# A change to a kernel

A Trainium2 kernel in Tile. Each change is traced through the code before it is run; then its result is given, and at the end why.

## The inputs

From the reference program:

~~~python
D_MODEL = 1024
BATCH = 1
SEQ = 512
DEPTH = 1
HEAD_DIM = 64
WIN_Q_HEADS = 8
WIN_KV_HEADS = 2
WIN_HALF = 128
DIL_SLOTS = 8
DIL_PAIRS = ((128, 1), (512, 4), (2048, 16))
N_DIL = len(DIL_PAIRS)
ROT_DIM = HEAD_DIM // 4
ROPE_THETA = 500000.0
MEM_LEN = 256
X_HEADS = 4
X_HEAD_DIM = D_MODEL // X_HEADS
D_FF = 2816
CONV_WIDTH = 3
WIN_WIDTH = WIN_Q_HEADS * HEAD_DIM
DIL_WIDTH = DIL_SLOTS * HEAD_DIM
MIX_WIDTH = WIN_WIDTH + DIL_WIDTH
A_Q = WIN_WIDTH
A_KV = WIN_KV_HEADS * HEAD_DIM
B_QKV = N_DIL * DIL_WIDTH
IN_WIDTH = A_Q + 2 * A_KV + 3 * B_QKV
SPLITS = (A_Q, A_Q + A_KV, A_Q + 2 * A_KV, A_Q + 2 * A_KV + B_QKV, A_Q + 2 * A_KV + 2 * B_QKV)
DEEPNORM_ALPHA = (2 * DEPTH) ** 0.25
DEEPNORM_BETA = (8 * DEPTH) ** -0.25
LN_EPS = 1e-5
NEG_INF = -1e30
POS_OFFSET_MAX = 4096
kernel_name = 'hymba_window_dilated_deepnorm_encoder'
~~~

The reference program's inputs, by name, type and shape:

~~~text
x: float32 [1, 512, 1024]
mem: float32 [1, 256, 1024]
positions: int32 [1, 512]
ln_in_g: float32 [1024]
ln_in_b: float32 [1024]
w_in: float32 [1, 1024, 5376]
attn_sink: float32 [1, 8]
g_win: float32 [1, 512]
g_dil: float32 [1, 512]
w_mix_out: float32 [1, 1024, 1024]
ln1_g: float32 [1, 1024]
ln1_b: float32 [1, 1024]
mem_ln_g: float32 [1, 1024]
mem_ln_b: float32 [1, 1024]
w_xq: float32 [1, 1024, 1024]
w_xk: float32 [1, 1024, 1024]
w_xv: float32 [1, 1024, 1024]
w_xo: float32 [1, 1024, 1024]
ln2_g: float32 [1, 1024]
ln2_b: float32 [1, 1024]
w_gate: float32 [1, 1024, 2816]
w_up: float32 [1, 1024, 2816]
conv_w: float32 [1, 3, 2816]
conv_b: float32 [1, 2816]
w_down: float32 [1, 2816, 1024]
ln3_g: float32 [1, 1024]
ln3_b: float32 [1, 1024]
~~~

## The kernel

This version passes the check below. Parts that the changes do not touch are left out, as marked.

~~~python
from contextlib import ExitStack
import numpy as np
import concourse.bass as bass
import concourse.tile as tile
from concourse import mybir
from concourse._compat import with_exitstack
F32 = mybir.dt.float32
F32R = mybir.dt.float32r
I32 = mybir.dt.int32
AF = mybir.ActivationFunctionType
ALU = mybir.AluOpType
PSUM = bass.MemoryType.PSUM
DRAM = bass.MemoryType.DRAM
P = 128
D = 1024
S = 512
NB = S // P
KD = D // P
MEM = 256
HD = 64
DFF = 2816
NF = DFF // P
ALPHA = 2.0 ** 0.25
EPS = 1e-5
NEG = -1e30
MAGIC = 12582912.0
TWO_PI = 6.283185307179586
# ... lines 28 to 30 left out
HALF_PI = 1.5707963267948966
PI_IN = 3.1415925
QA, KA, VA, QB, KB, VB = 0, 512, 640, 768, 2304, 3840
INV_FREQ = [
    1.0,
    0.1939227432012558,
    0.03760603070259094,
    0.007292664609849453,
    0.0014142135623842478,
    0.00027424818836152554,
    5.3182957344688475e-05,
    1.0313385246263351e-05,
]
MEM_AT = (2, 0)
WARM = (4, 10)
CI, CF, CS, CMA, CM1, CM3 = 0, 128, 129, 130, 514, 770
CW = 898
def constants():
    c = np.zeros((P, CW), np.float32)
    i = np.arange(P)[:, None]
    j = np.arange(384)[None, :]
    c[:, CI : CI + P] = np.eye(P)
    c[:, CMA : CMA + 384] = np.where(np.abs(j - 128 - i) <= 128, 0.0, NEG)
    c[:, CM1 : CM1 + 256] = np.where(np.abs(j[:, :256] - 64 - i) <= 64, 0.0, NEG)
    c[:, CM3 : CM3 + 128] = np.where(j[:, :128] % 4 == i % 4, 0.0, NEG)
    d = np.arange(P) % HD
    c[:, CF] = np.where(d < 16, np.array(INV_FREQ, np.float32)[d % 8], 0.0)
    c[:, CS] = np.where(d < 8, -1.0, 1.0)
    return c
@with_exitstack
def hymba_layer(ctx: ExitStack, tc: tile.TileContext, A, cst_d, out):
    nc = tc.nc
    X = mybir.AxisListType.X
    def pool(name, bufs=1, side="left", space=None):
        kw = {} if space is None else {"space": space}
        if space is None:
            kw["side"] = side
        return tc.tile_pool(name=name, bufs=bufs, **kw)
    cpool = ctx.enter_context(pool("const", side="right"))
    wpool = ctx.enter_context(pool("weights", side="right"))
    spool = ctx.enter_context(pool("small", bufs=3, side="right"))
    xpool = ctx.enter_context(pool("x2k", side="right"))
    spool.tile([P, 32], F32, tag="sfill", bufs=1, name="sfill")
    dpool = ctx.enter_context(tc.tile_pool(name="scratch", bufs=1, space=DRAM))
    cst = cpool.tile([P, CW], F32, name="cst")
    nc.scalar.dma_start(cst[:, 0:CMA], cst_d[:, 0:CMA])
    ident = cst[:, CI : CI + P]
    mhalf = cpool.tile([P, 1], F32, name="mhalf")
    nc.vector.memset(mhalf, -0.5)
    ones = cpool.tile([P, 2], F32, name="ones")
    nc.vector.memset(ones, 1.0)
    halfpi = cpool.tile([P, 1], F32, name="halfpi")
    nc.vector.memset(halfpi, HALF_PI)
    def halves(t):
        return [t[:, i * 512 : (i + 1) * 512] for i in range(2)]
    def gb_tiles(g, b):
        out = []
        for v in (g, b):
            t = wpool.tile([P, D], F32, tag="gb", bufs=2, name="gb")
            nc.sync.dma_start(t, v.partition_broadcast(P))
            out.append(halves(t))
        return out
    def power(out_, in_):
        nc.gpsimd.tensor_tensor(out_, in_, mhalf, ALU.pow)
    def moments(st):
        mv = spool.tile([P, 2], F32, tag="mv", name="mv")
        nc.vector.bn_aggr(mv, st)
        ve = spool.tile([P, 1], F32, tag="ve", name="ve")
        nc.vector.tensor_scalar_add(ve, mv[:, 1:2], EPS)
        rs = spool.tile([P, 1], F32, tag="rs", name="rs")
        power(rs, ve)
        return mv, rs
    def normalise(t, st, gt, bt):
        mv, rs = moments(st)
        th = halves(t)
        for i in range(2):
            nc.vector.scalar_tensor_tensor(th[i], th[i], mv[:, 0:1], gt[i], ALU.subtract, ALU.mult)
        for i in range(2):
            nc.vector.scalar_tensor_tensor(th[i], th[i], rs, bt[i], ALU.mult, ALU.add)
    def layer_norm(t, gt, bt):
        st = spool.tile([P, 2, 6], F32, tag="st", name="st")
        for i in range(2):
            nc.vector.bn_stats(st[:, i, :], t[:, i * 512 : (i + 1) * 512])
        normalise(t, st, gt, bt)
    def split(raw, shape, hp, htag, hb, lp, ltag, lb, eng=None):
        hi = hp.tile(shape, F32R, tag=htag, bufs=hb, name="hi")
        nc.scalar.copy(hi, raw)
        lo = lp.tile(shape, F32R, tag=ltag, bufs=lb, name="lo")
        (eng or nc.vector).tensor_tensor(lo, raw, hi.bitcast(F32), ALU.subtract)
        return hi, lo
    def wsplit(raw, shape, eng=None):
        return split(raw, shape, wpool, "hi", 6, wpool, "lo", 6, eng)
    def w_cols(w, c0, eng=None):
        raw = wpool.tile([P, KD, P], F32, tag="raw", bufs=3, name="raw")
        nc.sync.dma_start(raw, w.rearrange("(k p) f -> p k f", p=P)[:, :, c0 : c0 + P])
        return wsplit(raw, [P, KD, P], eng)
    def w_rows(w, k0, nk, c0, n, eng=None):
        raw = wpool.tile([P, nk, n], F32, tag="raw", bufs=3, name="raw")
        nc.sync.dma_start(
            raw, w[k0 * P : (k0 + nk) * P, c0 : c0 + n].rearrange("(k p) f -> p k f", p=P)
        )
        return wsplit(raw, [P, nk, n], eng)
    pe = {"pin": False}
    def on_pe(ins):
        if pe["pin"]:
            pe["pin"] = False
            tc.keep_in_program_order(ins)
    def pin():
        pe["pin"] = True
    def mm(o, l, r, first, last):
        on_pe(nc.tensor.matmul(o, l, r, start=first, stop=last))
    def gemm_fm(ps, wt, T, c0, n):
        whi, wlo = wt
        thi, tlo = T
        for k in range(KD):
            mm(ps, whi[:, k, :], thi[:, k, c0 : c0 + n], k == 0, False)
            mm(ps, whi[:, k, :], tlo[:, k, c0 : c0 + n], False, False)
            mm(ps, wlo[:, k, :], thi[:, k, c0 : c0 + n], False, k == KD - 1)
    def load_tm(w, c0, eng=None):
        return [w_rows(w, 2 * i, 2, c0, 512, eng) for i in range(KD // 2)]
    def gemm_tm(ps, wts, T, sel, k0=0, k1=KD):
        thi, tlo = T
        for k in range(k0, k1):
            whi, wlo = (t[:, k % 2, :] for t in wts[k // 2])
            mm(ps, sel(thi, k), whi, k == 0, False)
            mm(ps, sel(thi, k), wlo, False, False)
            mm(ps, sel(tlo, k), whi, False, k == KD - 1)
    def blk(b):
        return lambda t, k: t[:, k, b * P : (b + 1) * P]
    gs = ExitStack()
    gpool = gs.enter_context(pool("acc", space=PSUM))
    def ps_tile(tag, bufs, shape=None):
        return gpool.tile(shape or [P, 512], F32, tag=tag, bufs=bufs, name=tag)
    def g_tile():
        return ps_tile("g", 2)
    def s_tile():
        return ps_tile("s", 2, [P, 2, 512])
    def to_T(t, T, b):
        ps = s_tile()
        for i in range(KD):
            f = i % 4 * P
            on_pe(nc.tensor.transpose(ps[:, i // 4, f : f + P], t[:, i * P : (i + 1) * P], ident))
        for i in range(2):
            k = slice(4 * i, 4 * i + 4)
            src = ps[:, i, :].rearrange("p (k t) -> p k t", k=4)
            hi = T[0][:, k, b * P : (b + 1) * P]
            nc.scalar.copy(hi, src)
            nc.vector.tensor_tensor(T[1][:, k, b * P : (b + 1) * P], src, hi.bitcast(F32), ALU.subtract)
    mid = ExitStack()
    tpool = mid.enter_context(pool("tT"))
    mkv = mid.enter_context(pool("mkv"))
    def T_pair(n=S):
        return (
            tpool.tile([P, KD, n], F32R, tag="Thi", name="Thi"),
            tpool.tile([P, KD, n], F32R, tag="Tlo", name="Tlo"),
        )
# ... lines 187 to 191 left out
    gp = vs.enter_context(pool("dil", side="right"))
    w_in = A["w_in"][0]
    x2 = A["x"].rearrange("o s d -> (o s) d")
    oA, oB, oW = (p1.tile([P, NB, S], F32, name=n) for n in ("oA", "oB", "oW"))
    h = [(oA, oB)[b // 2][:, 2 * (b % 2) : 2 * (b % 2) + 2, :].rearrange("p a f -> p (a f)") for b in range(NB)]
    h_dram = dpool.tile([S, D], F32, name="h_dram")
    def load_x(b):
        nc.sync.dma_start(h[b], x2[b * P : (b + 1) * P, :])
    zs = mkv.tile([P, 4, S], F32, tag="km", name="zs")
    ones_t = zs[:, 0, 0:P]
    nc.vector.memset(ones_t, 1.0)
    brow = wpool.tile([1, D], F32, tag="gb", bufs=2, name="brow")
    nc.sync.dma_start(brow, A["ln_in_b"].partition_broadcast(1))
    gin = wpool.tile([P, D], F32, tag="gb", bufs=2, name="gin")
    gt = halves(gin)
    sbt = s_tile()
    bt = [sbt[:, n, :] for n in range(2)]
    wv0 = []
    def v_raw(i):
        src = w_in[2 * i * P : (2 * i + 2) * P, VB : VB + 512].rearrange("(k p) f -> p k f", p=P)
        if i < 3:
            raw = [wpool.tile([P, 2, 512], F32, tag="raw", bufs=3, name="raw")]
            nc.sync.dma_start(raw[0], src)
        else:
            raw = [xpool.tile([P, 1, 512], F32, tag="x", bufs=12, name="raw") for _ in range(2)]
            for k in range(2):
                nc.sync.dma_start(raw[k], src[:, k : k + 1, :])
        wv0.append([raw, [wpool.tile([P, 2, 512], F32R, tag=n, bufs=6, name=n) for n in ("hi", "lo")]])
    def v_parts(i):
        raw, (hi, lo) = wv0[i]
        n = 2 // len(raw)
        return [(r, hi[:, j * n : (j + 1) * n, :], lo[:, j * n : (j + 1) * n, :]) for j, r in enumerate(raw)]
    def v_hi(i):
        for raw, hi, _ in v_parts(i):
            nc.scalar.copy(hi, raw)
    def v_lo(i):
        for raw, hi, lo in v_parts(i):
            nc.vector.tensor_tensor(lo, raw, hi.bitcast(F32), ALU.subtract)
    load_x(0)
    nc.sync.dma_start(gin, A["ln_in_g"].partition_broadcast(P))
    v_raw(0)
    load_x(1)
    for i in range(1, 4):
        v_raw(i)
    load_x(2)
    load_x(3)
    nc.sync.dma_start(cst[:, CMA:], cst_d[:, CMA:])
    snk = cpool.tile([P, 8], F32, name="snk")
    nc.sync.dma_start(snk, A["attn_sink"].partition_broadcast(P)[:, 0, :])
    nsnk = cpool.tile([P, 8], F32, name="nsnk")
    cpool.tile([P, 40], F32, name="cfill")
    nc.vector.tensor_scalar_mul(nsnk, snk, -1.0)
    gwc, gdc = (p1.tile([P, 32], F32, name=n)[:, 0:NB] for n in ("gwc", "gdc"))
    gw4 = A["g_win"][0].rearrange("(s j d) -> s d j", s=2, d=HD)
    for i in range(2):
        nc.scalar.dma_start(gwc[i * HD : (i + 1) * HD, :], gw4[i])
    nc.scalar.dma_start(gdc, A["g_dil"][0].rearrange("(c p) -> p c", p=P))
    stT = p1.tile([P, 4, NB, 8], F32, name="stT")
    dnW = p1.tile([P, NB, 8], F32, name="dnW")
    hT = T_pair()
    vt = mkv.tile([P, NB, 512], F32, tag="vm", name="vt")
    LN = {}
    def stats(b):
        st = spool.tile([P, 2, 6], F32, tag="st", name="st")
        for i in range(2):
            nc.vector.bn_stats(st[:, i, :], h[b][:, i * 512 : (i + 1) * 512])
        mv, LN["rs", b] = moments(st)
        LN["mu", b] = mv[:, 0:1]
    def sums(b, part):
        junk = zs[:, 2:4, :].rearrange("p a f -> p (a f)")
        sm = spool.tile([P, 1], F32, tag="dn", name="sm")
        if part == 0:
            nc.scalar.activation(junk, h[b], AF.Copy, accum_out=sm)
            LN["sum", b] = sm
        else:
            nc.scalar.activation(junk, h[b], AF.Square, bias=LN["nm", b], accum_out=sm)
            LN["sq", b] = sm
    def neg_mean(b):
        LN["nm", b] = spool.tile([P, 1], F32, tag="mx", name="nm")
        nc.vector.tensor_scalar_mul(LN["nm", b], LN["sum", b], -1.0 / D)
    def root(b):
        ve = spool.tile([P, 1], F32, tag="ve", name="ve")
        nc.vector.tensor_scalar(ve, LN["sq", b], 1.0 / D, EPS, ALU.mult, ALU.add)
        LN["rs", b] = spool.tile([P, 1], F32, tag="rs", name="rs")
        power(LN["rs", b], ve)
    def gain(b):
        th = halves(h[b])
        for i in range(2):
            if ("mu", b) in LN:
                nc.vector.scalar_tensor_tensor(th[i], th[i], LN["mu", b], gt[i], ALU.subtract, ALU.mult)
            else:
                nc.vector.scalar_tensor_tensor(th[i], th[i], LN["nm", b], gt[i], ALU.add, ALU.mult)
    def shift(b):
        th = halves(h[b])
        for i in range(2):
            nc.vector.scalar_tensor_tensor(th[i], th[i], LN["rs", b], bt[i], ALU.mult, ALU.add)
    def turn(b):
        LN["T", b] = []
        for i in range(2):
            ps = ps_tile(("t", "o")[i], 1)
            for k in range(4):
                nc.tensor.transpose(
                    ps[:, k * P : (k + 1) * P], h[b][:, i * 512 + k * P : i * 512 + (k + 1) * P], ident
                )
            LN["T", b].append(ps.rearrange("p (k t) -> p k t", k=4))
    def t_hi(b):
        for i, src in enumerate(LN["T", b]):
            nc.scalar.copy(hT[0][:, 4 * i : 4 * i + 4, b * P : (b + 1) * P], src)
    def t_lo(b):
        for i, src in enumerate(LN["T", b]):
            hi, lo = (t[:, 4 * i : 4 * i + 4, b * P : (b + 1) * P] for t in hT)
            nc.vector.tensor_tensor(lo, src, hi.bitcast(F32), ALU.subtract)
    def spill(b):
        ah = oW[:, 2 * (b % 2) : 2 * (b % 2) + 2, :].rearrange("p a f -> p (a f)")
        nc.scalar.activation(ah, h[b], AF.Copy, scale=ALPHA)
        nc.scalar.dma_start(h_dram[b * P : (b + 1) * P, :], ah)
    with tc.manual_schedule(engines={nc.tensor.engine, nc.vector.engine, nc.scalar.engine}):
        spare = ps_tile("t", 1)
        def busy(n, ps=None):
            for _ in range(n):
                mm((spare if ps is None else ps)[:, 0:P], ones_t, ones_t, True, True)
        busy(WARM[0])
        for n in range(2):
            mm(bt[n], ones_t[0:1, :], brow[:, n * 512 : (n + 1) * 512], True, True)
        busy(WARM[1])
        vps = [g_tile(), g_tile()]
        two = s_tile()
        vps += [two[:, i, :] for i in range(2)]
        count = [0] * NB
        def v_mm(b, ks, a, w):
            for k in ks:
                mm(
                    vps[b], hT[a][:, k, b * P : (b + 1) * P], wv0[k // 2][1][w][:, k % 2, :],
                    count[b] == 0, count[b] == 3 * KD - 1,
                )
                count[b] += 1
        def hh(b, *ks):
            v_mm(b, ks, 0, 0)
        def lh(b, *ks):
            v_mm(b, ks, 1, 0)
        def hl(b, *ks):
            v_mm(b, ks, 0, 1)
        all_k = range(KD)
        stats(0)
        gain(0)
        shift(0)
        v_hi(0)
        turn(0)
        t_hi(0)
        stats(1)
        t_lo(0)
        v_hi(1)
        v_hi(2)
        busy(3, vps[1])
        hh(0, 0, 1)
        busy(4, vps[1])
        hh(0, 2, 3)
        lh(0, 0, 1, 2, 3)
        hh(0, 4, 5)
        lh(0, 4, 5)
        v_hi(3)
        hh(0, 6, 7)
        lh(0, 6, 7)
        gain(1)
        shift(1)
        turn(1)
        t_hi(1)
        v_lo(0)
        v_lo(1)
        sums(2, 0)
        neg_mean(2)
        t_lo(1)
        sums(3, 0)
        neg_mean(3)
        sums(2, 1)
        busy(3, vps[2])
        hh(1, *all_k)
        lh(1, *all_k)
        for b in range(2):
            hl(b, 0, 1, 2, 3)
        gain(2)
        root(2)
        sums(3, 1)
        v_lo(2)
        for b in range(2):
            hl(b, 4, 5)
        shift(2)
        spill(0)
        turn(2)
        t_hi(2)
        v_lo(3)
        for b in range(2):
            hl(b, 6, 7)
        gain(3)
        root(3)
        t_lo(2)
        shift(3)
        spill(1)
        hh(2, *all_k)
        hl(2, *all_k)
        turn(3)
        t_hi(3)
        t_lo(3)
        for b in range(2):
            nc.scalar.copy(vt[:, b, :], vps[b])
        lh(2, *all_k)
        hh(3, *all_k)
        hl(3, *all_k)
        lh(3, *all_k)
        spill(2)
        rc = cpool.tile([P, S], F32, name="rc")
        rsn = cpool.tile([P, S], F32, name="rsn")
        posi = zs[:, 0, :].bitcast(I32)
        nc.sync.dma_start(posi, A["positions"].partition_broadcast(P)[:, 0, :])
        ang = zs[:, 2, :]
        nc.vector.tensor_copy(ang, posi)
        nc.vector.tensor_scalar_mul(ang, ang, cst[:, CF : CF + 1])
        kk = zs[:, 1, :]
        nc.vector.tensor_scalar(kk, ang, 1.0 / TWO_PI, MAGIC, ALU.mult, ALU.add)
        nc.vector.tensor_scalar_add(kk, kk, -MAGIC)
        for cc in (C1, C2, C3):
            nc.vector.scalar_tensor_tensor(ang, kk, -cc, ang, ALU.mult, ALU.add)
        nc.vector.tensor_scalar(ang, ang, PI_IN, -PI_IN, ALU.min, ALU.max)
        nc.scalar.activation(rsn, ang, AF.Sin, scale=cst[:, CS : CS + 1])
        nc.vector.scalar_tensor_tensor(kk, ang, -1.0, ang, ALU.mult, ALU.max)
        nc.scalar.activation(rc, kk, AF.Sin, scale=-1.0, bias=halfpi)
        for b in range(2, 4):
            nc.scalar.copy(vt[:, b, :], vps[b])
        spill(3)
    SWAP = [(i + 8 if i < 8 else i - 8 if i < 16 else i) for i in range(32)]
    rn = [0]
    def rope(ps, view, dest):
        rn[0] += 1
        zc, sh = zs[:, rn[0] % 2, :], zs[:, 2 + rn[0] % 2, :]
        nc.vector.tensor_tensor(zc, ps, rc, ALU.mult)
        nc.vector.stream_shuffle(sh, ps, SWAP)
        nc.gpsimd.tensor_tensor(sh, sh, rsn, ALU.mult)
        nc.gpsimd.tensor_tensor(view[1](dest), view[0](zc), view[0](sh), ALU.add)
    def ident_view(t):
        return t
    NAT = (ident_view, ident_view)
    RES = (lambda t: t.rearrange("p (i r) -> p i r", r=4), lambda t: t.rearrange("p (r i) -> p i r", r=4))
    m1 = cst[:, CM1 : CM1 + 256]
    m2 = cst[:, CM1 + 64 : CM1 + 192]
    mB = cst[:, CM1 : CM1 + 384].rearrange("p (a b) -> p a b", b=192)[:, :, 64:192]
    mA = cst[:, CMA : CMA + 384]
    ka = p1.tile([P, S], F32, name="ka")
    sq = ka
    va = p1.tile([P, NB, P], F32, name="va")
    Q = {}
    V = {0: vt}
# ... lines 443 to 447 left out
    def advance():
        try:
            wake[0] = now[0] + next(queue[0][2])
            return True
        except StopIteration:
            queue.pop(0)
            wake[0] = now[0]
            return False
    def tick(w=1.0):
        now[0] += w
        while queue:
            name, needs, _ = queue[0]
            if wake[0] > now[0] or any(ready.get(n, 1e9) > now[0] for n in needs):
                return
            advance()
    def force():
        name, needs, _ = queue[0]
        assert all(n in ready for n in needs), (name, needs)
        advance()
    def done(name):
        while any(q[0] == name for q in queue):
            force()
    XB = 12
    def x_tile(shape, dt, key):
        while sum(e[1] for e in held) >= XB:
            force()
        t = xpool.tile(shape, dt, tag="x", bufs=XB, name="x")
        held.append([key, True])
        return t
    def x_free(*keys):
        for e in held:
            if e[0] in keys:
                e[1] = False
    def mmt(o, l, r, first, last, w=1.0):
        mm(o, l, r, first, last)
        tick(w)
    LAG = 24
    def chunk_fm(key, wt, view=None):
        whi, wlo = wt
        ps = g_tile()
        for k in range(KD):
            mmt(ps, whi[:, k, :], hT[0][:, k, :], k == 0, False)
            mmt(ps, whi[:, k, :], hT[1][:, k, :], False, False)
            mmt(ps, wlo[:, k, :], hT[0][:, k, :], False, k == KD - 1)
        return ps
    def proj(key, wt, view, dest=None):
        ps = chunk_fm(key, wt)
        if dest is None:
            dest = Q[key] = x_tile([P, S], F32, key)
        rope(ps, view, dest)
        ready[key] = now[0] + LAG
    def proj_b(n, g, c):
        proj((n, g, c), w_cols(w_in, (KB if n == "k" else QB) + g * 512 + c * P), RES if g else NAT)
    def proj_w(c):
        raw = wpool.tile([P, KD, 2, HD], F32, tag="raw", bufs=3, name="raw")
        w4 = w_in[:, QA : QA + 512].rearrange("(k p) (s h d) -> s h p k d", p=P, s=2, h=4)
        for i in range(2):
            nc.sync.dma_start(raw[:, :, i, :], w4[i, c])
        proj(("w", c), wsplit(raw.rearrange("p k s d -> p k (s d)"), [P, KD, P]), NAT)
    def proj_va():
        ps = chunk_fm("va", w_cols(w_in, VA))
        vz = x_tile([P, S], F32, "va")
        nc.scalar.copy(vz, ps)
        ready["va"] = now[0] + 8
        def item():
            tp = ps_tile("t", 1, [P, 4, P])
            for b in range(NB):
                nc.tensor.transpose(tp[:, b, :], vz[:, b * P : (b + 1) * P], ident)
            nc.vector.tensor_copy(va, tp)
            x_free("va")
            yield 4
        queue.append(("va", ["va"], item()))
    def v_group(g):
        wts = load_tm(w_in, VB + g * 512)
        vg = V[g] = (
            gp.tile([P, NB, 512], F32, name="vg") if g == 1 else mkv.tile([P, NB, 512], F32, tag="vm", name="vg")
        )
        for u in range(NB):
            ps = g_tile()
            for k in range(KD):
                whi, wlo = (t[:, k % 2, :] for t in wts[k // 2])
                thi, tlo = (t[:, k, :].rearrange("p (i r) -> p r i", r=4)[:, u, :] for t in hT)
                mmt(ps, thi, whi, k == 0, False)
                mmt(ps, thi, wlo, False, False)
                mmt(ps, tlo, whi, False, k == KD - 1)
            nc.scalar.copy(vg[:, u, :], ps)
        ready["v", g] = now[0] + 6
    SCALE = -(HD ** -0.5)
    HJ = (slice(0, HD), slice(HD, P))
    def transposes(*groups):
        out = []
        for i, srcs in enumerate(groups):
            if i % 2 == 0:
                two = s_tile()
            tp = two[:, i % 2, :].rearrange("p (k t) -> p k t", k=4)
            for k, s_ in enumerate(srcs):
                nc.tensor.transpose(tp[:, k, :], s_, ident)
            out.append((tp, len(srcs)))
        pts = []
        for tp, n in out:
            pT = p2.tile([P, 4, P], F32, tag="pT", bufs=5, name="pT")
            nc.scalar.copy(pT[:, :n, :], tp[:, :n, :])
            pts.append(pT)
        return pts
    def pv(o, parts):
        for i, (t0, t1, lhs, rhs) in enumerate(parts):
            for j in range(2):
                nc.tensor.matmul(
                    o[HJ[j], t0:t1], lhs(j), rhs(j), start=i == 0, stop=i == len(parts) - 1
                )
    def item_a(c):
# ... lines 559 to 576 left out
        for u in range(4):
            nk = 256 if u else P
            bk, c0 = cols[u]
            pu = p2.tile([P, 2, nk], F32, tag="p", bufs=4, name="pu")
# ... lines 581 to 589 left out
        lo = [pu[:, j, 0:P] for pu in pus for j in range(2)]
# ... lines 591 to 596 left out
        def vj(kb):
            return lambda j: vt[:, kb, c * P + j * HD : c * P + (j + 1) * HD]
# ... lines 599 to 610 left out
    def item_b(c, then=None):
# ... lines 612 to 620 left out
        for u in range(4):
            pu = p2.tile([P, 2, 2, P], F32, tag="p", bufs=4, name="pu")
# ... lines 623 to 638 left out
        def vj(g, u):
            return lambda j: V[g][:, u, c * P + j * HD : c * P + (j + 1) * HD]
        def pj(g, u):
            return lambda j: pts[u][:, 2 * (g - 1) + j, :]
        pv(o, [(u * P, (u + 1) * P, vj(g, u), pj(g, u)) for u in range(4) for g in (1, 2)])
        nc.scalar.copy(oB[:, c, :].rearrange("p (i r) -> p r i", r=4), o.rearrange("p (r i) -> p r i", r=4))
    def item_w(c, then=None):
        q = Q["w", c]
        st = spool.tile([P, NB, 2], F32, tag="ast", bufs=2, name="ast")
        pus = []
        def qk(bs):
# ... lines 650 to 654 left out
            for b in bs:
                nk = (min(NB, b + 2) - max(0, b - 1)) * P
                mo = P if b == 0 else 0
                pu = p2.tile([P, 2, 386], F32, tag="p", bufs=4, name="pu")
# ... lines 659 to 669 left out
        def pb(j, b, kb):
            off = (kb - max(0, b - 1)) * P
            return pus[b][:, j, off : off + P]
# ... lines 673 to 677 left out
        rd = spool.tile([P, NB, 2], F32, tag="rd", bufs=1, name="rd")
# ... lines 679 to 685 left out
        rb = p2.tile([P, NB, P], F32, tag="p", bufs=4, name="rb")
# ... lines 687 to 695 left out
        two = s_tile()
# ... lines 697 to 701 left out
        t2 = p2.tile([P, 4, P], F32, tag="pT", bufs=5, name="pT")
        nc.scalar.copy(t2, tp[0])
        fw = p2.tile([P, S], F32, tag="p", bufs=4, name="fw")
# ... lines 705 to 707 left out
        def vj(kb):
            return lambda j: va[:, kb, HJ[j]]
# ... lines 710 to 722 left out
        for i in range(4):
            if i == 0:
                nc.scalar.activation(sq, oW[:, i, :], AF.Square)
            else:
                tmp = p2.tile([P, S], F32, tag="p", bufs=4, name="tmp")
# ... lines 728 to 732 left out
    def mem_load(b):
        if b == 0:
            for v in ("mem_ln_g", "mem_ln_b"):
                t = wpool.tile([P, D], F32, tag="gb", bufs=2, name="gm")
                tc.keep_in_program_order(nc.sync.dma_start(t, A[v][0].partition_broadcast(P)))
                gbm.append(halves(t))
            mx = oB[:, 2:4, :].rearrange("p a f -> p (a f)")
        else:
            mx = wpool.tile([P, D], F32, tag="hi", bufs=6, name="mx")
        tc.keep_in_program_order(nc.sync.dma_start(mx, A["mem"].rearrange("o s d -> (o s) d")[b * P : (b + 1) * P, :]))
        mxs[b] = mx
# ... lines 744 to 747 left out
        two = s_tile()
# ... lines 749 to 756 left out
    def item_m1():
        yield from mem_T(0, mxs[0])
    def item_m2():
        yield from mem_T(1, mxs[1])
    def rms_scale(sq_, name):
        ps = ps_tile("o", 1, [P, NB, 2])
        for b in range(NB):
            mm(ps[:, b, :], sq_[:, b * P : (b + 1) * P], ones, True, True)
        ra = spool.tile([P, NB], F32, tag=name, bufs=1, name=name)
        nc.vector.tensor_scalar(ra, ps[:, :, 0], 1.0 / 512, EPS, ALU.mult, ALU.add)
        nc.gpsimd.tensor_tensor(ra, ra, mhalf.to_broadcast([P, NB]), ALU.pow)
        return ra
    def split_gain(T, k, src, gcol):
        hi = T[0][:, k, :]
        nc.scalar.activation(hi, src, AF.Identity, scale=gcol)
        nc.vector.scalar_tensor_tensor(T[1][:, k, :], src, gcol, hi.bitcast(F32), ALU.mult, ALU.subtract)
    def add(name, needs, gen):
        queue.append((name, needs, gen))
    pin()
    with tc.manual_schedule(engines={nc.tensor.engine}):
        def bkeys(c):
            return [(n, g, c) for g in (1, 2) for n in ("k", "q")] + [("v", 1), ("v", 2)]
        def keys_a(c):
            return [("k", 0, c), ("q", 0, c)]
# ... lines 781 to 821 left out
        def item_c():
# ... lines 823 to 826 left out
            for b in range(NB):
                hp[b] = hpool.tile([P, D], F32, name=f"h{b}")
                nc.sync.dma_start(hp[b], h_dram[b * P : (b + 1) * P, :])
            sel = cs.tile([HD, 8, HD], F32R, name="sel")
            nc.gpsimd.memset(sel.bitcast(F32), 0.0)
            stw = cs.tile([P, NB, 4, 32], F32, tag="n2", bufs=2, name="stw")
            lnd = cs.tile([P, 2, NB, 8], F32, tag="n2", bufs=2, name="lnd")
            rh = wpool.tile([HD, 2, S], F32R, tag="gb", bufs=2, name="rh")
# ... lines 835 to 853 left out
            xw, rr = (cs.tile([8, 2, S], F32, tag="n4", bufs=2, name=n) for n in ("xw", "rr"))
            lb = cs.tile([8, S], F32, tag="n2", bufs=2, name="lb")
            def edge(t):
                return t.rearrange("p (a b) -> p a b", b=64)
            def strided(t):
                return t.rearrange("p (i r) -> p r i", r=4)
# ... lines 860 to 874 left out
            sd = cs.tile([P, S], F32, tag="n2", bufs=2, name="sd")
# ... lines 876 to 891 left out
        kmT = mkv.tile([P, KD, MEM], F32, tag="km", name="kmT")
# ... lines 893 to 903 left out
        vm = mkv.tile([P, 2, D], F32, tag="vm", name="vm")
        def xv_rows(i, hf, pss, w):
            for b in range(2):
                for k in (2 * i, 2 * i + 1):
                    whi, wlo = (t[:, k % 2, :] for t in w)
                    th, tl = (t[i][:, k % 2, b * P : (b + 1) * P] for t in memT)
                    mmt(pss[b], th, whi, k == 0, False)
                    mmt(pss[b], th, wlo, False, False)
                    mmt(pss[b], tl, whi, False, k == KD - 1)
        def proj_xv(hf, pss, i0=0, i1=KD // 2):
            for i in range(i0, i1):
                xv_rows(i, hf, pss, w_rows(A["w_xv"][0], 2 * i, 2, hf * 512, 512))
            if i1 == KD // 2:
                for b in range(2):
                    nc.scalar.copy(vm[:, b, hf * 512 : (hf + 1) * 512], pss[b])
        pv_ = s_tile()
        proj_xv(0, [pv_[:, i, :] for i in range(2)])
        while "w" not in hp:
            force()
        w_mix = A["w_mix_out"][0]
        def load_win(c0):
            wa = w_mix[0:512, c0 : c0 + 512].rearrange("(s j d) f -> s d j f", s=2, d=HD)
            wts = []
            for i in range(2):
                raw = wpool.tile([P, 2, 512], F32, tag="raw", bufs=3, name="raw")
                for s2 in range(2):
                    nc.sync.dma_start(raw[s2 * HD : (s2 + 1) * HD], wa[s2][:, 2 * i : 2 * i + 2, :])
                wts.append(wsplit(raw, [P, 2, 512], nc.gpsimd))
            return wts
        def load_dil(c0):
            return [w_rows(w_mix, 4 + 2 * i, 2, c0, 512, nc.gpsimd) for i in range(2)]
        def mix_part(ps, wts, b, k0, t):
            for k in range(4):
                whi, wlo = (w[:, k % 2, :] for w in wts[k // 2])
                thi, tlo = (T[:, k0 + k, b * P : (b + 1) * P] for T in mT)
                t(ps, thi, whi, k == 0, False)
                t(ps, thi, wlo, False, False)
                t(ps, tlo, whi, False, k == 3)
        for hf in range(2):
            wts = load_win(hf * 512)
            for b in range(NB):
                ps = g_tile()
                mix_part(ps, wts, b, 0, mmt)
                hs = hp[b][:, hf * 512 : (hf + 1) * 512]
                nc.vector.scalar_tensor_tensor(hs, ps, hp["w"][:, b : b + 1], hs, ALU.mult, ALU.add)
        while queue:
            force()
    h = [hp[b] for b in range(NB)]
    g1, b1 = gb_tiles(A["ln1_g"][0], A["ln1_b"][0])
    wts = [load_dil(hf * 512) for hf in range(2)]
    def dil_mm(b, hf):
        ps = g_tile()
        mix_part(ps, wts[hf], b, 4, mm)
        return ps
    def dil_add(b, hf, ps):
        hs = h[b][:, hf * 512 : (hf + 1) * 512]
        nc.vector.scalar_tensor_tensor(hs, ps, hp["d"][:, b : b + 1], hs, ALU.mult, ALU.add)
    pin()
    with tc.manual_schedule(engines={nc.tensor.engine}):
        pss = [dil_mm(0, hf) for hf in range(2)]
        hp["d"] = rms_scale(hp["sd"], "rad_")
        for hf in range(2):
            dil_add(0, hf, pss[hf])
        layer_norm(h[0], g1, b1)
        for b in (1, 2):
            for hf in range(2):
                dil_add(b, hf, dil_mm(b, hf))
            layer_norm(h[b], g1, b1)
        p1s.close()
    U = ctx.enter_context(pool("uT", side="right"))
    def U_pair():
        return (
            U.tile([P, KD, S], F32R, tag="Uhi", name="Uhi"),
            U.tile([P, KD, S], F32R, tag="Ulo", name="Ulo"),
        )
# ... lines 979 to 982 left out
    QT = {}
    KV = {}
    st_x = {}
    def split_ps(hi, lo, ps):
        nc.scalar.copy(hi, ps)
        nc.vector.tensor_tensor(lo, ps, hi.bitcast(F32), ALU.subtract)
    def x2(shape, names):
        return [xpool.tile(shape, F32R, tag="x", bufs=XB, name=n) for n in names]
    def evac_q(c, ps):
        QT[c] = x2([P, S], ("qh", "ql"))
        split_ps(*QT[c], ps)
    def proj_q(c):
        ps = g_tile()
        gemm_fm(ps, w_cols(w_xq, c * P), h1T, 0, S)
        evac_q(c, ps)
    def kv(hd):
        k_ = split(kmT[:, 2 * hd : 2 * hd + 2, :], [P, 2, MEM], xpool, "x", XB, xpool, "x", XB)
        v_ = split(vm[:, :, hd * 256 : (hd + 1) * 256], [P, 2, 256], xpool, "x", XB, xpool, "x", XB)
        KV[hd] = k_ + v_
    def x_scores(hd):
        kh, kl = KV[hd][0:2]
        s = s_tile().rearrange("p a (c k) -> p (a c) k", c=2)
        px = wpool.tile([P, NB, MEM], F32, tag="gb", bufs=2, name="px")
        st_x[hd] = px
# ... lines 1007 to 1013 left out
        for b2 in range(2):
            mx, dn = (spool.tile([P, 2], F32, tag=n, name=n) for n in ("mx", "dn"))
# ... lines 1016 to 1027 left out
    def x_turn(hd):
        px = st_x[hd]
        tp = s_tile()
        hl = st_x["t", hd] = [xp.tile([P, 2, S], F32R, tag=n, bufs=1, name=n) for n in ("ph", "pl")]
        for kb in range(2):
            for b in range(NB):
                nc.tensor.transpose(tp[:, kb, b * P : (b + 1) * P], px[:, b, kb * P : (kb + 1) * P], ident)
        for kb in range(2):
            split_ps(hl[0][:, kb, :], hl[1][:, kb, :], tp[:, kb, :])
    def x_pv(hd):
        ph, pl = st_x["t", hd]
        vh, vl = KV[hd][2:4]
        pss = [ps_tile("o", 1), ps_tile("t", 1)]
        for kb in range(2):
            for cc in range(2):
                f = slice(cc * P, (cc + 1) * P)
                mm(pss[cc], vh[:, kb, f], ph[:, kb, :], kb == 0, False)
                mm(pss[cc], vl[:, kb, f], ph[:, kb, :], False, False)
                mm(pss[cc], vh[:, kb, f], pl[:, kb, :], False, kb == 1)
        for cc in range(2):
            split_ps(oT[0][:, 2 * hd + cc, :], oT[1][:, 2 * hd + cc, :], pss[cc])
    pin()
    with tc.manual_schedule(engines={nc.tensor.engine}):
        to_T(h[0], h1T, 0)
        for hf in range(2):
# ... lines 1053 to 1086 left out
        wo = load_tm(w_xo, 0)
        def xo_evac(b, hf, ps):
            hs = h[b][:, hf * 512 : (hf + 1) * 512]
            nc.vector.scalar_tensor_tensor(hs, hs, ALPHA, ps, ALU.mult, ALU.add)
# ... lines 1091 to 1109 left out
        def xo_1(b):
            ps = g_tile()
            gemm_tm(ps, wo, oT, blk(b))
            xo_evac(b, 1, ps)
            layer_norm(h[b], g2, b2)
# ... lines 1115 to 1119 left out
        xo_1(3)
        mid.close()
    fp = ctx.enter_context(pool("ffn"))
    cw = fp.tile([88, P], F32, name="cw")
    nc.scalar.dma_start(cw[0:66, :], A["conv_w"][0].rearrange("j (c p) -> (j c) p", p=P))
    nc.scalar.dma_start(cw[66:88, :], A["conv_b"][0].rearrange("(c p) -> c p", p=P))
    cwT = fp.tile([P, 128], F32, name="cwT")[:, 0:88]
    act = fp.tile([P, NF, S], F32, name="act")
    pre = {}
    pin()
    with tc.manual_schedule(engines={nc.tensor.engine}):
        pre = [[None, ps_tile("t", 1)], [None, ps_tile("o", 1)], [None, g_tile()], [None, g_tile()]]
        def pre_gemm(i, s2):
            if s2 == 0:
                pre[i][0] = w_cols(A[("w_gate", "w_up")[i % 2]][0], i // 2 * P)
            gemm_fm(pre[i][1][:, s2 * 256 : (s2 + 1) * 256], pre[i][0], h2T, s2 * 256, 256)
        to_T(h[2], h2T, 2)
        pre_gemm(0, 0)
        pre_gemm(1, 0)
        tp = s_tile()[:, 0, 0:88]
        nc.tensor.transpose(tp, cw, ident[0:88, 0:88])
        nc.vector.tensor_copy(cwT, tp)
# ... lines 1142 to 1147 left out
    for f in range(NF):
        if f < 2:
            pg, pu = pre[2 * f][1], pre[2 * f + 1][1]
        else:
            wg = w_cols(A["w_gate"][0], f * P)
            wu = w_cols(A["w_up"][0], f * P)
            pg = g_tile()
            pu = s_tile()[:, 0, :]
            gemm_fm(pg, wg, h2T, 0, S)
            gemm_fm(pu, wu, h2T, 0, S)
        c = fp.tile([P, S], F32, tag="c", bufs=3, name="c")
        nc.scalar.activation(c, pg, AF.Identity, scale=cwT[:, 22 + f : 23 + f], bias=cwT[:, 66 + f : 67 + f])
        nc.vector.scalar_tensor_tensor(
            c[:, 1:S], pg[:, 0 : S - 1], cwT[:, f : f + 1], c[:, 1:S], ALU.mult, ALU.add
        )
        nc.vector.scalar_tensor_tensor(
            c[:, 0 : S - 1], pg[:, 1:S], cwT[:, 44 + f : 45 + f], c[:, 0 : S - 1], ALU.mult, ALU.add
        )
        nc.scalar.activation(c, c, AF.Gelu)
        nc.vector.tensor_tensor(act[:, f, :], c, pu, ALU.mult)
    g3, b3 = (wpool.tile([P, D], F32, tag="gb", bufs=2, name="gb3") for _ in range(2))
    nc.sync.dma_start(g3, A["ln3_g"][0].partition_broadcast(P))
    nc.sync.dma_start(b3, A["ln3_b"][0].partition_broadcast(P))
    gs.close()
    with tc.tile_pool(name="down", bufs=1, space=PSUM) as dps:
        acc = [[dps.tile([P, 512], F32, name=f"acc{b}_{i}") for i in range(2)] for b in range(NB)]
        KO = NF - 6
        def down_q(k, w, a, b, f, a_):
            whi, wlo = w
            ahi, alo = a
            t = slice(b * P, (b + 1) * P)
            o = acc[b][f.start // 512][:, a_]
            mm(o, ahi[:, t], whi[:, 0, f], k == 0, False)
            mm(o, ahi[:, t], wlo[:, 0, f], False, False)
            mm(o, alo[:, t], whi[:, 0, f], False, k == NF - 1)
        def down_k(k, w, a, b):
            for i in range(2):
                down_q(k, w, a, b, slice(i * 512, (i + 1) * 512), slice(0, 512))
        def down_ops(k):
            w = w_rows(A["w_down"][0], k, 1, 0, D)
            a = split(act[:, k, :], [P, S], xpool, "x", 12, xpool, "x", 12)
            return w, a
        for k in range(KO):
            w, a = down_ops(k)
            for b in range(NB):
                down_k(k, w, a, b)
        last = [down_ops(k) for k in range(KO, NF)]
        o2 = out.rearrange("o s d -> (o s) d")
        for b in range(NB):
            q = 2
            st = spool.tile([P, q, 6], F32, tag="stq", bufs=1, name="st")
            w_ = D // q
            for i in range(q):
                f = slice(i * w_, (i + 1) * w_)
                a_ = slice(i * w_ % 512, i * w_ % 512 + w_)
                for n, (w, a) in enumerate(last):
                    down_q(KO + n, w, a, b, f, a_)
                nc.vector.scalar_tensor_tensor(
                    h[b][:, f], h[b][:, f], ALPHA, acc[b][i * w_ // 512][:, a_], ALU.mult, ALU.add
                )
                nc.vector.bn_stats(st[:, i, :], h[b][:, f])
            mv, rs = moments(st)
            for i in range(2):
                f = slice(i * 512, (i + 1) * 512)
                nc.vector.scalar_tensor_tensor(h[b][:, f], h[b][:, f], mv[:, 0:1], g3[:, f], ALU.subtract, ALU.mult)
                nc.vector.scalar_tensor_tensor(h[b][:, f], h[b][:, f], rs, b3[:, f], ALU.mult, ALU.add)
                nc.sync.dma_start(o2[b * P : (b + 1) * P, f], h[b][:, f])
_INS = [
    "x", "mem", "positions", "ln_in_g", "ln_in_b", "w_in", "attn_sink", "g_win", "g_dil", "w_mix_out",
    "ln1_g", "ln1_b", "mem_ln_g", "mem_ln_b", "w_xq", "w_xk", "w_xv", "w_xo", "ln2_g", "ln2_b",
    "w_gate", "w_up", "conv_w", "conv_b", "w_down", "ln3_g", "ln3_b",
]
def kernel(**inputs):
    import concourse.bacc as bacc
    from concourse.bass_utils import run_bass_kernel_spmd
    nc = bacc.Bacc("TRN2", target_bir_lowering=False, num_devices=1)
    arrays, A = {}, {}
    for name in _INS:
        a = np.ascontiguousarray(inputs[name])
        arrays[f"in_{name}_dram"] = a
        A[name] = nc.dram_tensor(
# ... lines 1229 to 1231 left out
    cst = nc.dram_tensor("in_constants_dram", (P, CW), F32, kind="ExternalInput").ap()
    out = nc.dram_tensor("out_0_dram", (1, S, D), F32, kind="ExternalOutput").ap()
    with tile.TileContext(nc, schedule_with_timeline_sim=True) as tc:
        hymba_layer(tc, A, cst, out)
    r = run_bass_kernel_spmd(nc, [arrays], core_ids=[0])
    return r.results[0]["out_0_dram"]
~~~

## The check

Each version is built for the chip and then run in the instruction-level simulator with its race detector on. The run must end, and the outputs must be finite and agree with the reference within bounds. A version can fail by a data race, a semaphore race, a deadlock, NaN or inf, wrong values, a read of memory that it has not written, or a refusal by the build. The simulator fills memory that was never written with NaN and refuses most reads of bytes that still belong to an earlier tile. Tile gives a tile its slot at its first write; tiles of one tag take their slots in the order in which the code first writes them, while other ready work may be reordered; a deadlock over slots is found when the kernel is built. The race detector takes semaphore waits and drains, with what follows from them, as order. Queue order serves between TensorE's matmuls and transposes, except in the row-tile case below; on another engine it does not order a compute instruction's write after an earlier compute instruction's read, whatever the distance. It also counts as data races, when nothing orders them, two engines on one PSUM bank and 32-partition quadrant, reads included; two matmuls from different row tiles of one tiling mode into one bank and quadrant; and two Pool instructions in which different Q7 cores both read or both write the same 16 partitions, the cores being counted from each operand's start partition. A wait on an engine's compute instruction covers its earlier compute instructions. Most reads of SBUF or PSUM bytes last written under another tensor's name are refused, padding included.

## Change 1, to the kernel above

~~~diff
--- before.py
+++ after.py
@@ -42,7 +42,7 @@
     1.0313385246263351e-05,
 ]
 MEM_AT = (2, 0)
-WARM = (4, 10)
+WARM = (6, 6)
 CI, CF, CS, CMA, CM1, CM3 = 0, 128, 129, 130, 514, 770
 CW = 898
 def constants():
@@ -70,10 +70,9 @@
     wpool = ctx.enter_context(pool("weights", side="right"))
     spool = ctx.enter_context(pool("small", bufs=3, side="right"))
     xpool = ctx.enter_context(pool("x2k", side="right"))
-    spool.tile([P, 32], F32, tag="sfill", bufs=1, name="sfill")
+    spool.tile([P, 20], F32, tag="sfill", bufs=1, name="sfill")
     dpool = ctx.enter_context(tc.tile_pool(name="scratch", bufs=1, space=DRAM))
     cst = cpool.tile([P, CW], F32, name="cst")
-    nc.scalar.dma_start(cst[:, 0:CMA], cst_d[:, 0:CMA])
     ident = cst[:, CI : CI + P]
     mhalf = cpool.tile([P, 1], F32, name="mhalf")
     nc.vector.memset(mhalf, -0.5)
@@ -200,8 +199,12 @@
     zs = mkv.tile([P, 4, S], F32, tag="km", name="zs")
     ones_t = zs[:, 0, 0:P]
     nc.vector.memset(ones_t, 1.0)
-    brow = wpool.tile([1, D], F32, tag="gb", bufs=2, name="brow")
-    nc.sync.dma_start(brow, A["ln_in_b"].partition_broadcast(1))
+    vt = mkv.tile([P, NB, 512], F32, tag="vm", name="vt")
+    rows = vt.rearrange("p (v n) f -> p v n f", v=2)
+    for v, name in enumerate(("ln_in_g", "ln_in_b")):
+        nc.vector.memset(rows[:, v], 0.0)
+        nc.scalar.dma_start(rows[0:1, v].rearrange("p n f -> p (n f)"), A[name].partition_broadcast(1))
+    nc.scalar.dma_start(cst[:, 0:CMA], cst_d[:, 0:CMA])
     gin = wpool.tile([P, D], F32, tag="gb", bufs=2, name="gin")
     gt = halves(gin)
     sbt = s_tile()
@@ -228,7 +231,6 @@
         for raw, hi, lo in v_parts(i):
             nc.vector.tensor_tensor(lo, raw, hi.bitcast(F32), ALU.subtract)
     load_x(0)
-    nc.sync.dma_start(gin, A["ln_in_g"].partition_broadcast(P))
     v_raw(0)
     load_x(1)
     for i in range(1, 4):
@@ -244,12 +246,11 @@
     gwc, gdc = (p1.tile([P, 32], F32, name=n)[:, 0:NB] for n in ("gwc", "gdc"))
     gw4 = A["g_win"][0].rearrange("(s j d) -> s d j", s=2, d=HD)
     for i in range(2):
-        nc.scalar.dma_start(gwc[i * HD : (i + 1) * HD, :], gw4[i])
-    nc.scalar.dma_start(gdc, A["g_dil"][0].rearrange("(c p) -> p c", p=P))
+        nc.sync.dma_start(gwc[i * HD : (i + 1) * HD, :], gw4[i])
+    nc.sync.dma_start(gdc, A["g_dil"][0].rearrange("(c p) -> p c", p=P))
     stT = p1.tile([P, 4, NB, 8], F32, name="stT")
     dnW = p1.tile([P, NB, 8], F32, name="dnW")
     hT = T_pair()
-    vt = mkv.tile([P, NB, 512], F32, tag="vm", name="vt")
     LN = {}
     def stats(b):
         st = spool.tile([P, 2, 6], F32, tag="st", name="st")
@@ -311,8 +312,12 @@
             for _ in range(n):
                 mm((spare if ps is None else ps)[:, 0:P], ones_t, ones_t, True, True)
         busy(WARM[0])
+        gps = [g_tile(), g_tile()]
         for n in range(2):
-            mm(bt[n], ones_t[0:1, :], brow[:, n * 512 : (n + 1) * 512], True, True)
+            mm(gps[n], ones_t, rows[:, 0, n, :], True, True)
+            nc.scalar.copy(gt[n], gps[n])
+        for n in range(2):
+            mm(bt[n], ones_t, rows[:, 1, n, :], True, True)
         busy(WARM[1])
         vps = [g_tile(), g_tile()]
         two = s_tile()
@@ -332,6 +337,18 @@
         def hl(b, *ks):
             v_mm(b, ks, 0, 1)
         all_k = range(KD)
+        first = {}
+        def w_raw(n, c0):
+            first[n] = [wpool.tile([P, KD, P], F32, tag="raw", bufs=3, name="raw")]
+            nc.sync.dma_start(first[n][0], w_in.rearrange("(k p) f -> p k f", p=P)[:, :, c0 : c0 + P])
+        def w_hi(n):
+            first[n].append(wpool.tile([P, KD, P], F32R, tag="hi", bufs=6, name="hi"))
+            nc.scalar.copy(first[n][1], first[n][0])
+        def w_lo(n):
+            raw, hi = first[n]
+            lo = wpool.tile([P, KD, P], F32R, tag="lo", bufs=6, name="lo")
+            nc.vector.tensor_tensor(lo, raw, hi.bitcast(F32), ALU.subtract)
+            first[n] = (hi, lo)
         stats(0)
         gain(0)
         shift(0)
@@ -341,63 +358,66 @@
         stats(1)
         t_lo(0)
         v_hi(1)
-        v_hi(2)
         busy(3, vps[1])
         hh(0, 0, 1)
-        busy(4, vps[1])
+        busy(2, vps[1])
+        lh(0, 0, 1)
+        v_hi(2)
         hh(0, 2, 3)
-        lh(0, 0, 1, 2, 3)
+        lh(0, 2, 3)
+        v_hi(3)
+        gain(1)
+        shift(1)
         hh(0, 4, 5)
         lh(0, 4, 5)
-        v_hi(3)
         hh(0, 6, 7)
-        lh(0, 6, 7)
-        gain(1)
-        shift(1)
         turn(1)
         t_hi(1)
+        lh(0, 6, 7)
+        stats(2)
+        sums(3, 0)
+        t_lo(1)
         v_lo(0)
-        v_lo(1)
-        sums(2, 0)
-        neg_mean(2)
-        t_lo(1)
-        sums(3, 0)
-        neg_mean(3)
-        sums(2, 1)
-        busy(3, vps[2])
+        w_raw("k", KB)
         hh(1, *all_k)
         lh(1, *all_k)
+        neg_mean(3)
+        sums(3, 1)
+        v_lo(1)
+        w_raw("q", QB)
         for b in range(2):
             hl(b, 0, 1, 2, 3)
         gain(2)
-        root(2)
-        sums(3, 1)
-        v_lo(2)
-        for b in range(2):
-            hl(b, 4, 5)
         shift(2)
         spill(0)
         turn(2)
         t_hi(2)
-        v_lo(3)
+        v_lo(2)
         for b in range(2):
-            hl(b, 6, 7)
+            hl(b, 4, 5)
+        hh(2, *all_k)
         gain(3)
         root(3)
         t_lo(2)
+        lh(2, *all_k)
+        w_hi("k")
+        v_lo(3)
+        spill(1)
         shift(3)
-        spill(1)
-        hh(2, *all_k)
-        hl(2, *all_k)
+        hl(2, 0, 1, 2, 3, 4, 5)
         turn(3)
         t_hi(3)
+        w_lo("k")
         t_lo(3)
+        for b in range(3):
+            hl(b, 6, 7)
+        w_hi("q")
+        w_lo("q")
         for b in range(2):
             nc.scalar.copy(vt[:, b, :], vps[b])
-        lh(2, *all_k)
         hh(3, *all_k)
+        lh(3, *all_k)
         hl(3, *all_k)
-        lh(3, *all_k)
         spill(2)
         rc = cpool.tile([P, S], F32, name="rc")
         rsn = cpool.tile([P, S], F32, name="rsn")
@@ -497,7 +517,8 @@
         rope(ps, view, dest)
         ready[key] = now[0] + LAG
     def proj_b(n, g, c):
-        proj((n, g, c), w_cols(w_in, (KB if n == "k" else QB) + g * 512 + c * P), RES if g else NAT)
+        wt = first.pop(n) if g == c == 0 else w_cols(w_in, (KB if n == "k" else QB) + g * 512 + c * P)
+        proj((n, g, c), wt, RES if g else NAT)
     def proj_w(c):
         raw = wpool.tile([P, KD, 2, HD], F32, tag="raw", bufs=3, name="raw")
         w4 = w_in[:, QA : QA + 512].rearrange("(k p) (s h d) -> s h p k d", p=P, s=2, h=4)
@@ -952,7 +973,7 @@
     g1, b1 = gb_tiles(A["ln1_g"][0], A["ln1_b"][0])
     wts = [load_dil(hf * 512) for hf in range(2)]
     def dil_mm(b, hf):
-        ps = g_tile()
+        ps = g_tile() if b != 1 else s_tile()[:, 0, :] if hf else ps_tile("t", 1)
         mix_part(ps, wts[hf], b, 4, mm)
         return ps
     def dil_add(b, hf, ps):
@@ -1168,9 +1189,11 @@
     g3, b3 = (wpool.tile([P, D], F32, tag="gb", bufs=2, name="gb3") for _ in range(2))
     nc.sync.dma_start(g3, A["ln3_g"][0].partition_broadcast(P))
     nc.sync.dma_start(b3, A["ln3_b"][0].partition_broadcast(P))
-    gs.close()
-    with tc.tile_pool(name="down", bufs=1, space=PSUM) as dps:
-        acc = [[dps.tile([P, 512], F32, name=f"acc{b}_{i}") for i in range(2)] for b in range(NB)]
+    with gs:
+        acc = [[ps_tile("t", 1), ps_tile("o", 1)]]
+        for b in range(1, NB):
+            two = s_tile() if b != 2 else None
+            acc.append([g_tile(), g_tile()] if two is None else [two[:, i, :] for i in range(2)])
         KO = NF - 6
         def down_q(k, w, a, b, f, a_):
             whi, wlo = w
@@ -1194,18 +1217,19 @@
         last = [down_ops(k) for k in range(KO, NF)]
         o2 = out.rearrange("o s d -> (o s) d")
         for b in range(NB):
-            q = 2
-            st = spool.tile([P, q, 6], F32, tag="stq", bufs=1, name="st")
-            w_ = D // q
-            for i in range(q):
-                f = slice(i * w_, (i + 1) * w_)
-                a_ = slice(i * w_ % 512, i * w_ % 512 + w_)
+            q = 4 if b == NB - 1 else 2
+            st = spool.tile([P, 4, 6], F32, tag="stq", bufs=1, name="st")
+            for f0, w_ in ((0, 512), (512, 256), (768, 256)) if q == 4 else ((0, 512), (512, 512)):
+                f = slice(f0, f0 + w_)
+                a_ = slice(f0 % 512, f0 % 512 + w_)
                 for n, (w, a) in enumerate(last):
                     down_q(KO + n, w, a, b, f, a_)
                 nc.vector.scalar_tensor_tensor(
-                    h[b][:, f], h[b][:, f], ALPHA, acc[b][i * w_ // 512][:, a_], ALU.mult, ALU.add
+                    h[b][:, f], h[b][:, f], ALPHA, acc[b][f0 // 512][:, a_], ALU.mult, ALU.add
                 )
-                nc.vector.bn_stats(st[:, i, :], h[b][:, f])
+                for g0 in range(f0, f0 + w_, D // q):
+                    nc.vector.bn_stats(st[:, g0 * q // D, :], h[b][:, g0 : g0 + D // q])
+            mv, rs = moments(st[:, 0:q, :])
             mv, rs = moments(st)
             for i in range(2):
                 f = slice(i * 512, (i + 1) * 512)
~~~

### Trace

1. Hunks in order.
   - WARM becomes (6, 6), the counts of warm-up matmuls.
   - `sfill` shrinks from [P, 32] to [P, 20], and the early load of `cst[:, 0:CMA]` is removed here.
   - `brow` goes. `vt` (tag `vm`) moves up and its view `rows` receives memsets and two one-row DMAs; the `cst` load follows on the scalar queue.
   - The DMA of `ln_in_g` into `gin` goes.
   - `gwc` and `gdc` loads move to the sync queue, and the old `vt` line goes.
   - Two `g` PSUM tiles, `gps`, carry the gain broadcast and are copied into `gin`; `bt` is built with K=128.
   - `w_raw`, `w_hi`, `w_lo` and `first` prefetch the first K and Q weights through tags `raw`, `hi`, `lo`.
   - The opening schedule is reordered; block 2 uses `stats` instead of `sums`/`root`.
   - `proj_b` pops the prefetched pair when `g == c == 0`.
   - `dil_mm` uses PSUM tags `t` and `s` for block 1.
   - The `down` PSUM pool is replaced by tiles of `gs`: `t`, `o`, `s`, `g`, `g`, `s`.
   - The final loop uses `st` of [P, 4, 6], q of 2 or 4, and a `moments` call on a slice.

2. `sfill` and `st`: `sfill` falls from 128 to 80 bytes, and `stq` grows from 2*6*4 = 48 to 4*6*4 = 96 bytes. The net is zero, so space in `small` does not move materially.

3. Is `rows` fully written before the matmuls read it? `nc.vector.memset(rows[:, v], 0.0)` covers [P, 2, 512] for v = 0 and 1, the whole of `vt`. The DMA then overwrites partition 0, and Tile orders it after the memset as a write after a write. `mm(gps[n], ones_t, rows[:, 0, n, :], True, True)` sums 128 rows, of which 127 are zero: the gain reaches every partition. F32 operands, N = 512, one bank: legal. `bt` is the same with v = 1. Values hold.

4. Who writes `gin` before `gain(0)`? `nc.scalar.copy(gt[n], gps[n])` writes columns 0-511 and 512-1023, both under the name `gin`, and is issued before `stats(0)`. `gain` reads `gt[i]` on VectorE, and Tile adds the wait. No unwritten column remains.

5. Could the `g` slots deadlock? `gps` takes both slots; `vps = [g_tile(), g_tile()]` takes them next. The first write to `vps[1]` is `busy(3, vps[1])`, and the first to `vps[0]` is `hh(0, 0, 1)`. Here the order of first writes deserves care: with `gps[0]`, `gps[1]` both released by scalar copies that stand first on ScalarE and depend only on earlier matmuls, either slot comes free without waiting on a later instruction. The preceding version also had `busy(3, vps[1])` ahead of `hh(0, ...)`, so that order is unaltered, and the new release dependency points backwards only.

6. Slots of `raw`, 3 buffers: `v_raw(0..2)` fill them. `w_raw("k", KB)` is placed after `v_lo(0)`, the last reader of the first slot; `w_raw("q", QB)` is after `v_lo(1)`. Neither waits on a later instruction of a fixed engine. Slots of `hi` and `lo`, 6 each: four of `wv0` plus k and q make exactly six. The next split reuses slot 0 after `hl(3, 0...)`, already issued on the PE by then. No cycle.

7. Accumulation counts: block 0 gets hh 8, lh 2+2+2+2 = 8, hl 4+2+2 = 8, total 24 = 3*KD. Block 1 gets 8+8+8. Block 2 gets hh 8, lh 8, hl 6 then 2 = 24. Block 3 gets 24. Start and stop fall on counts 0 and 23. `v_hi(i)` and `v_lo(i)` precede their users: `v_hi(1)` before `hh(0, 2, 3)`, `v_lo(2)` before `hl(b, 4, 5)`, `v_lo(3)` before `hl(b, 6, 7)`.

8. Block 2 statistics: `stats(2)` sets `LN["mu", 2]` and `LN["rs", 2]`, so `gain(2)` takes the `mu` branch. Block 3 keeps `sums(3, 0)`, `neg_mean(3)`, `sums(3, 1)`, `gain(3)`, `root(3)`. `rs` has three buffers; the fourth, for block 3, follows `shift(0)`, which is the last reader of the first. `vt[:, b, :]` is overwritten only after the PE has read `rows`, an ordering Tile tracks.

9. `first.pop(n)` returns the tuple `(hi, lo)` stored by `w_lo`; shape [P, KD, P] matches `w_cols`. The call sites lie partly in omitted lines, so their order is not checked here.

10. PSUM at the end: `t` 1, `o` 1, `g` 2, `s` 2 tiles of two banks make 8 banks. The `acc` entries map to t, o; one `s`; two `g`; the other `s`: eight distinct banks. `with gs:` closes the stack afterwards. For `dil_mm(1, hf)`, hf = 0 uses `t` and hf = 1 half of an `s` tile; each is one bank, and `dil_add` reads it. No two accumulators share a bank.

11. The final loop. For b = 0, q = 2, pieces (0, 512) and (512, 512). With `D // q` = 512, g0 = 0 writes `st[:, 0*2//1024]` = group 0, and g0 = 512 writes 512*2//1024 = group 1. Groups 2 and 3 get nothing. For b = 3, q = 4, step 256: g0 = 0, 256 from the first piece, then 512, then 768 give groups 0, 1, 2, 3. All four are written.

12. Which groups are read? The added line is `mv, rs = moments(st[:, 0:q, :])`, correct for both values of q. The unchanged line after it, `mv, rs = moments(st)`, remains. The hunk header announces 19 new lines, and the shown lines come to 19 with both calls present, so the second call is real. It runs `nc.vector.bn_aggr(mv, st)` over all four groups, and its results replace the right ones.

13. At b = 0 that `bn_aggr` reads bytes 48 to 95 of each partition of `st`. In the old code `st` had exactly q = 2 groups, so the same call was sound. Does anything else write those bytes? The tag `stq` appears only in this loop, with `bufs=1`; the first tile in that slot is the b = 0 one, and blocks 1 and 2 also skip groups 2 and 3. Block 3, which fills them, comes last. The read is therefore of memory never written, on every schedule.

14. Ranking: the opening schedule, the prefetch and the PSUM reassignment close above. The leftover `moments(st)` is certain and first met at b = 0, where the unwritten half of `st` is read. The forecast is a failure by reading memory that was never written.

Verdict before the run: it reads memory that it has not written, or goes out of bounds (chance of passing: 3 in 100).

### Result

The version read memory that it had not written, or went out of bounds.

~~~text
RuntimeError: Attempt to read data for sbuf tensor st_7060 (id: 850) accessed memory that's partially uninitialized
~~~

## Trying a fix

Steps 12 and 13 found this fault. The message's sbuf tensor `st_7060` fits the [P, 4, 6] tile `st` of tag `stq`: at b = 0 only groups 0 and 1 are written, and the leftover `moments(st)` reads all four. Only that line has to go; the sliced call before it stays.

~~~diff
--- before.py
+++ after.py
@@ -1231,5 +1231,4 @@
                     nc.vector.bn_stats(st[:, g0 * q // D, :], h[b][:, g0 : g0 + D // q])
             mv, rs = moments(st[:, 0:q, :])
-            mv, rs = moments(st)
             for i in range(2):
                 f = slice(i * 512, (i + 1) * 512)
~~~

The remaining call reads groups 0 and 1 for blocks 0 to 2 and all four, of 256 columns each, for block 3, and each of those is written. No tile size changes; the calls to `mv`, `ve` and `rs` tiles fall by one per block. The other `moments` calls pass fully written tiles. The first fault may have hidden a wrong value or a race in the reordered opening or the reassigned PSUM tiles, though the trace found none. Chance of passing: 88 in 100.

The patched version stopped with an error in the simulator.

~~~text
RuntimeError: I-7261: start=False matmul into s_6455 outside an open accumulation group in that PSUM bank (none started, already stopped, or the data belongs to another group): missing start=True?
~~~

### A second try, on top of the first

The first fault is gone; another that it hid now shows. In the message, `s_6455` is the tile of tag `s` behind `acc[3]`, and `start=False` belongs to `down_q`. For `acc[3][1]` the loop over `KO` opens one group over 512 columns at k = 0. The change's pieces (512, 256) and (768, 256) then finish it in turn. The first piece's last `mm` has k == NF - 1 = 21 and stops the group; the second piece's first has k = 16, so it adds with no start into a stopped group. The opening needs one stop, after all its columns. Moving the stop to the last piece would have VectorE read an open group between the pieces. Keeping the matmuls at 512 columns avoids that, while the inner loop keeps block 3's four statistics groups. No other printed accumulation is cut this way.

~~~diff
--- before.py
+++ after.py
@@ -1220,5 +1220,5 @@
             q = 4 if b == NB - 1 else 2
             st = spool.tile([P, 4, 6], F32, tag="stq", bufs=1, name="st")
-            for f0, w_ in ((0, 512), (512, 256), (768, 256)) if q == 4 else ((0, 512), (512, 512)):
+            for f0, w_ in ((0, 512), (512, 512)):
                 f = slice(f0, f0 + w_)
                 a_ = slice(f0 % 512, f0 % 512 + w_)
~~~

Each bank now has one start at k = 0 and one stop at k = 21, both over 512 columns, and no matmul follows the stop. Block 3 writes statistics groups 0 and 1 from its first piece and 2 and 3 from its second, 256 columns each, so `bn_aggr` weighs equal counts. No space total changes. Blocks 0 to 2 had already run before this error, so mainly the final comparison and the race report remain open. Chance of passing: 90 in 100.

The patched version passed the check.

The run confirms both cures for the simulator (the patched version was not run on a chip). All of block 3's second-half matmuls now precede its add; the 256-column pieces are given up, the four statistics groups kept. The second forecast's "Blocks 0 to 2 had already run" is unproven: the error shows that TensorE had reached block 3, not that VectorE had finished the earlier blocks.

## Why change 1 failed

Two rules decide the case. By the check, memory that was never written may as a rule not be read. Before the change the shape `[P, q, 6]` with q = 2 protected the whole-tile call: both groups were written.

The second rule comes from the simulator's message: in this kernel a matmul with `start=False` needs, for the simulator, an accumulation group still open in its bank. Before the change each bank's last six values of k were added over all 512 columns in one piece, so nothing followed the stop.

A chip would be harmed by the first fault (not run): by the code, the second call's `mv` and `rs` replace the good ones, so blocks 0 to 2 would be normalised with leftover bytes counted in. The second differs. The Trainium skill's page "PSUM — Partial Sum Buffer" says that the last-matmul flag has no observable effect on trn2 and that bits stay set until the next start, so the later piece should still have been added.

The trace in hindsight. Steps 11 to 13 decided the first fault. Step 11 recounts correctly: groups 0 and 1 for q = 2, and 0, 1, 2, 3 for q = 4. Step 12's count of 19 new lines holds, so both `moments` calls stand, and step 13's bytes 48 to 95 are groups 2 and 3 at 24 bytes each.

Step 9 rested on left-out call sites and said so. The patched version keeps the reordered opening, the prefetch, the `dil_mm` change and the `with gs:` accumulators, so its passing settles those doubts for the simulator.

The trace named no second fault. Step 7 counted starts and stops for the opening only, and step 11 took the pieces (512, 256) and (768, 256) for their statistics alone. The same count over `down_q` would have found two stops for the one start in block 3's second bank.

To carry over. When a change enlarges a tile to its largest case and adds a sliced call, check that the old whole-tile call is gone, and for each trip compare the groups written with the groups read. When it cuts the tail of an accumulation into column pieces, count the starts and stops in each PSUM bank.
